# A change to a kernel

A Trainium2 kernel in Tile. Each change is traced through the code before it is run; then its result is given, and at the end why.

## The inputs

From the reference program:

~~~python
D_MODEL = 2048
BATCH = 1
SEQ = 256
DEPTH = 1
RWKV_WIDTH = D_MODEL // 2
RWKV_HEAD_DIM = 64
RWKV_HEADS = RWKV_WIDTH // RWKV_HEAD_DIM
DECAY_LORA = max(32, int(round(1.8 * RWKV_WIDTH ** 0.5 / 32)) * 32)
AAA_LORA = max(32, int(round(1.8 * RWKV_WIDTH ** 0.5 / 32)) * 32)
GATE_LORA = max(32, int(round(0.6 * RWKV_WIDTH ** 0.8 / 32)) * 32)
RWKV_COLS = 3 * RWKV_WIDTH + DECAY_LORA + AAA_LORA + GATE_LORA
RWKV_SPLITS = (RWKV_WIDTH, 2 * RWKV_WIDTH, 3 * RWKV_WIDTH,
               3 * RWKV_WIDTH + DECAY_LORA, 3 * RWKV_WIDTH + DECAY_LORA + AAA_LORA)
GN_EPS = 64e-5
L2_EPS = 1e-12
POOL_WIDTH = D_MODEL // 2
POOL_WINDOWS = (2, 4, 8, 16)
POOL_GROUPS = len(POOL_WINDOWS)
POOL_GROUP_DIM = POOL_WIDTH // POOL_GROUPS
IN_COLS = RWKV_COLS + POOL_WIDTH + 2 * D_MODEL
IN_SPLITS = (RWKV_COLS, RWKV_COLS + POOL_WIDTH, RWKV_COLS + POOL_WIDTH + D_MODEL)
D_FF = int(math.ceil(8 * D_MODEL / 3 / 256)) * 256
MACARON_WEIGHT = 0.5
NORM_EPS = 1e-6
def setup_inputs(seed: int = 0) -> dict:
    key = jax.random.key(seed)
    ks = iter(jax.random.split(key, 40))
    L, D, W = DEPTH, D_MODEL, RWKV_WIDTH
    def nrm(shape, scale):
        return jax.random.normal(next(ks), shape, jnp.float32) * scale
    def gain(shape):
        return 1.0 + nrm(shape, 0.1)
    return {
        'x': nrm((BATCH, SEQ, D), 1.0),
        'ln_ffn1_pre': gain((L, D)),
        'ln_ffn1_post': gain((L, D)),
        'ffn1_gate': nrm((L, D, D_FF), D ** -0.5),
        'ffn1_up': nrm((L, D, D_FF), D ** -0.5),
        'ffn1_down': nrm((L, D_FF, D), D_FF ** -0.5),
        'ln_mix_pre': gain((L, D)),
        'ln_mix_post': gain((L, D)),
        'w_in': nrm((L, D, IN_COLS), D ** -0.5),
        'rwkv_mu': jax.random.uniform(next(ks), (L, RWKV_COLS), jnp.float32),
        'rwkv_w0': jax.random.uniform(next(ks), (L, W), jnp.float32, -6.0, -0.5),
        'rwkv_w2': nrm((L, DECAY_LORA, W), 0.1),
        'rwkv_a0': nrm((L, W), 0.3),
        'rwkv_a2': nrm((L, AAA_LORA, W), 0.1),
        'rwkv_g2': nrm((L, GATE_LORA, W), GATE_LORA ** -0.5),
        'rwkv_k_k': 0.85 + nrm((L, W), 0.1),
        'rwkv_k_a': gain((L, W)),
        'rwkv_r_k': nrm((L, RWKV_HEADS, RWKV_HEAD_DIM), 0.1),
        'rwkv_gn_w': gain((L, W)),
        'rwkv_gn_b': nrm((L, W), 0.01),
        'w_proj_a': nrm((L, W, D), W ** -0.5),
        'pool_w': nrm((L, POOL_GROUPS, POOL_GROUP_DIM, POOL_GROUP_DIM), POOL_GROUP_DIM ** -0.5),
        'pool_scale': gain((L, POOL_WIDTH)),
        'w_proj_b': nrm((L, POOL_WIDTH, D), POOL_WIDTH ** -0.5),
        'w_out': nrm((L, D, D), D ** -0.5),
        'ln_ffn2_pre': gain((L, D)),
        'ln_ffn2_post': gain((L, D)),
        'ffn2_gate': nrm((L, D, D_FF), D ** -0.5),
        'ffn2_up': nrm((L, D, D_FF), D ** -0.5),
        'ffn2_down': nrm((L, D_FF, D), D_FF ** -0.5),
    }
def setup_inputs(seed=0):
    import zlib
    import numpy as np
    out = dict(_drawn_inputs(seed))
    spreads = {}
    factors = {'rwkv_w2': 3.902, 'rwkv_gn_b': 8.0}
    for name, (base, spread) in spreads.items():
        noise = np.random.default_rng([zlib.crc32(name.encode()), seed]).standard_normal(out[name].shape)
        drawn = base * np.exp(spread * noise) if base else spread * noise
        out[name] = jnp.asarray(drawn.astype(out[name].dtype))
    for name, factor in factors.items():
        out[name] = (out[name] * factor).astype(out[name].dtype)
    return out
~~~

## The kernel

This version passes the check below. Parts that the changes do not touch are left out, as marked.

~~~python
import heapq
import itertools
import math
from collections import deque
from contextlib import ExitStack
import concourse.bass as bass
import concourse.tile as tile
from concourse import mybir
from concourse.masks import make_identity
F32 = mybir.dt.float32
F32R = mybir.dt.float32r
AF = mybir.ActivationFunctionType
ALU = mybir.AluOpType
AX = mybir.AxisListType
PSUM = bass.MemoryType.PSUM
P = 128
D = 2048
S = 256
DFF = 5632
NKD = D // P
NKF = DFF // P
W = 1024
NKW = W // P
HD = 64
C = 64
NCH = S // C
RCOLS = 3360
POOL_WINDOWS = (2, 4, 8, 16)
NORM_EPS = 1e-6
GN_EPS = 64e-5
DECAY_C = math.exp(-0.5)
W32_BUFS = 4
WS_BUFS = 5
BOOST = 2000
MM, MC = 0.2265, 0.12
TT = 0.45
NUNITS = 33
STAG = 10
TRAIL = 16
AHEAD = (5.0, 6.0)
TURNS = [[4.2, 5.3, 6.4, 7.5], [5.3, 6.0, 6.7, 7.4]]
WARM = 12
TB = 4
# ... lines 44 to 49 stand in the diff
class Block:
    def __init__(s, tc, ctx):
        s.tc = tc
        s.nc = nc = tc.nc
# ... lines 54 to 60 stand in the diff
        s.tp = E(tc.tile_pool(name="tp", bufs=TB))
        s.sp = E(tc.tile_pool(name="sp", bufs=4))
        s.dp = E(tc.tile_pool(name="dp", bufs=1, space=bass.MemoryType.DRAM))
        s.pm = E(tc.tile_pool(name="pm", bufs=4, space=PSUM))
        s.pt = E(tc.tile_pool(name="pt", bufs=4, space=PSUM))
        s.ident = s.const([P, P], "ident")
        make_identity(nc, s.ident)
        s.mhalf = s.const([P, 16], "mhalf")
        nc.gpsimd.memset(s.mhalf, -0.5)
    def nm(s, p):
        s.n += 1
        return f"{p}_{s.n}"
    def const(s, shape, name, dt=F32):
        return s.cp.tile(list(shape), dt, tag=name, name=name)
    def unit(s, shape=(P, 1024), dt=F32, p="u"):
        return s.up.tile(list(shape), dt, tag="u", name=s.nm(p))
    def tmp(s, p="t"):
        return s.tp.tile([P, 512], F32, tag="t", name=s.nm(p))
    def rtmp(s, p="r"):
        return s.tp.tile([P, 256], F32, tag="r", name=s.nm(p), bufs=3)
    def small(s, w, tag, bufs=4):
        return s.sp.tile([P, w], F32, tag=tag, name=s.nm(tag), bufs=bufs)
    def psum(s, p="pt"):
        return s.pt.tile([P, 512], F32, tag="pt", name=s.nm(p))
    def at(s, t, fn):
        s.n += 1
        heapq.heappush(s.events, (t, s.n, fn))
    def run(s):
        E = mybir.EngineType
        with s.tc.manual_schedule(engines={E.PE, E.Activation, E.DVE}):
            while s.items or s.events:
                while s.events and (s.events[0][0] <= s.now or not s.items):
                    heapq.heappop(s.events)[2]()
                if s.items:
                    t, fn = s.items.popleft()
# ... lines 96 to 101 stand in the diff
        else:
            w32 = s.wp.tile([P, 1024], F32, tag="w32", name=s.nm("w32"), bufs=W32_BUFS)
        s.nc.sync.dma_start(out=w32[:, :n * cw].rearrange("p (k c) -> p k c", k=n),
                            in_=w[j * P:(j + n) * P, c0:c0 + cw]
                            .rearrange("(k p) c -> p k c", p=P))
        return w32
    def two(s, w32, j, n, cw, hold=False):
        if hold:
            wH, wL = s.unit(dt=F32R, p="kH"), s.unit(dt=F32R, p="kL")
        else:
            wH = s.wp.tile([P, 1024], F32R, tag="wH", name=s.nm("wH"), bufs=WS_BUFS)
            wL = s.wp.tile([P, 1024], F32R, tag="wL", name=s.nm("wL"), bufs=WS_BUFS)
        v, vH, vL = [t[:, :n * cw].rearrange("p (k c) -> p k c", k=n)
                     for t in (w32, wH, wL)]
        with s.tc.high_priority(offset=BOOST):
            s.nc.scalar.copy(vH, v)
            s.nc.vector.tensor_tensor(out=vL, in0=v, in1=vH.bitcast(F32), op=ALU.subtract)
        return [(j + i, vH[:, i], vL[:, i]) for i in range(n)]
    def load_w(s, w, k0, nk, c0, cw, hold=False):
        out = []
        step = max(1, 1024 // cw)
        for j in range(k0, k0 + nk, step):
            n = min(step, k0 + nk - j)
            out += s.two(s.get_w(w, j, n, c0, cw), j, n, cw, hold)
        return out
    def split_w(s, fill):
        w32 = s.wp.tile([P, 1024], F32, tag="w32", name=s.nm("w32"), bufs=W32_BUFS)
        wH = s.wp.tile([P, 1024], F32R, tag="wH", name=s.nm("wH"), bufs=WS_BUFS)
        wL = s.wp.tile([P, 1024], F32R, tag="wL", name=s.nm("wL"), bufs=WS_BUFS)
        fill(w32.rearrange("p (a b) -> p a b", a=2))
        s.nc.scalar.copy(wH, w32)
        s.nc.vector.tensor_tensor(out=wL, in0=w32, in1=wH.bitcast(F32), op=ALU.subtract)
        return [t.rearrange("p (a b) -> p a b", a=2) for t in (wH, wL)]
    def mm3(s, ps, aH, aL, bH, bL, start, stop):
        nc = s.nc
# ... lines 137 to 143 stand in the diff
            (wH, wL), (xH, xL) = ws[k], at(k)
            s.mm3(pss[h], xH[:, h * P:h * P + P], xL[:, h * P:h * P + P], wH, wL,
                  k == 0, k == KT - 1)
        def keep(tiles):
            ws.update((k, (wH, wL)) for k, wH, wL in tiles)
        def both(k0, k1):
            for k2 in range(k0, k1, 4):
                if k2 == 8:
                    s.soften()
                keep(s.load_w(w, k2, min(4, k1 - k2), c0, 512))
                for k in range(k2, min(k2 + 4, k1)):
                    do(k, 0)
# ... lines 156 to 163 stand in the diff
        if xs:
# ... lines 165 to 209 stand in the diff
        bank = {}
        for b in ("f0", "f1", "l0", "l1"):
            bank[b] = s.pm.tile([P, 512], F32, tag="mm", name=s.nm("mm"))
        for b in ("p1", "p5", "p6", "p7"):
            bank[b] = s.psum("ms")
        std = KT - K0
        left = dict(f0=std + n, f1=std, l0=std + n, l1=std + n, p1=n, p5=n, p6=n, p7=n)
        new = set(bank)
        def mul(b, x, wt):
            left[b] -= 1
            s.mm3(bank[b], *x, *wt, b in new, left[b] == 0)
            new.discard(b)
        def rows(k, h):
# ... lines 223 to 310 stand in the diff
        def get(k, n):
            w32[k] = (n, s.get_w(w, k, n, c0, 512, own=True))
        def split(k):
            n, t = w32[k]
            keep(s.two(t, k, n, 512))
        E = mybir.EngineType
        with s.tc.manual_schedule(engines={E.PE, E.Activation, E.DVE, E.SP}):
            ps = s.psum("warm")
            for _ in range(WARM):
                s.nc.tensor.transpose(ps[:, :P], s.ident, s.ident)
            load(0, 0)
            load(1, 0)
            load(None, None)
            get(0, 1)
            get(1, 1)
            get(2, 1)
            get(3, 1)
            for c in range(1, 4):
                load(0, c)
                get(4 * c, 2)
                load(1, c)
                get(4 * c + 2, 2)
            split(0)
            turn(0, 0)
            split(1)
            turn(1, 0)
            split(2)
            split(3)
            for k in range(KT):
                do(k, 0)
                do(k, 1)
                if k % 2 == 0 and k + 4 < KT:
                    turn(k // 2 % 2, k // 4 + 1)
                    split(k + 4)
# ... lines 345 to 348 left out
    def tok_g(s, w, c0, at, KT, evac):
        pss = [s.pm.tile([P, 512], F32, tag="mm", name=s.nm("mm")) for _ in range(2)]
        for k0 in range(0, KT, 4):
            for k, wH, wL in s.load_w(w, k0, min(4, KT - k0), c0, 512):
                xH, xL = at(k)
                for h in range(2):
                    s.mm3(pss[h], xH[:, h * P:h * P + P], xL[:, h * P:h * P + P], wH, wL,
                          k == 0, k == KT - 1)
                    yield 3 * MM
        with s.tc.high_priority(offset=BOOST):
            for h in range(2):
                evac(h, pss[h])
    def pair_g(s, w, cols, at, KT, kh, evacs):
        pss = [[s.pm.tile([P, 512], F32, tag="mm", name=s.nm("mm")) for _ in range(2)]
               for _ in cols]
        for k0, k1 in ((0, kh), (kh, KT)):
            for i, c0 in enumerate(cols):
                for k, wH, wL in s.load_w(w, k0, k1 - k0, c0, 512):
                    xH, xL = at(k)
# ... lines 368 to 375 left out
    def ch_g(s, w, c0, cw, at, KT, evac, kstep):
        blocks = [(b, min(P, cw - b)) for b in range(0, cw, P)]
        banks = [s.pm.tile([P, 512], F32, tag="mm", name=s.nm("mc"))
                 for _ in range(0, len(blocks), 2)]
        for k0 in range(0, KT, kstep):
            for k, wH, wL in s.load_w(w, k0, min(kstep, KT - k0), c0, cw):
                xH, xL = at(k)
                for i, (b, m) in enumerate(blocks):
                    o = banks[i // 2][:m, i % 2 * S:i % 2 * S + S]
                    h_, l_ = wH[:, b:b + m], wL[:, b:b + m]
                    one = k == 0 and i % 2 == 0
# ... lines 387 to 391 left out
        with s.tc.high_priority(offset=BOOST):
            evac([bk.rearrange("p (i t) -> p i t", i=2) for bk in banks])
    def rstd(s, ss, n, r):
        nc = s.nc
        t = s.small(1, "rt", bufs=2)
        nc.vector.tensor_reduce(out=t, in_=ss, axis=AX.X, op=ALU.add)
        t2 = s.small(1, "rt2", bufs=2)
        nc.vector.tensor_scalar(out=t2, in0=t, scalar1=1.0 / n, scalar2=NORM_EPS,
                                op0=ALU.mult, op1=ALU.add)
        nc.gpsimd.tensor_tensor(out=r, in0=t2, in1=s.mhalf[:, :1], op=ALU.pow)
    def new_T(s, nu):
        return [(s.unit((P, 4, S), F32R, "xH"), s.unit((P, 4, S), F32R, "xL"))
                for _ in range(nu)]
    @staticmethod
    def T_at(T):
        return lambda k: (T[k // 4][0][:, k % 4], T[k // 4][1][:, k % 4])
    def transpose_split(s, src, T, j, h, gT=None):
        nc = s.nc
        ps = s.psum("tr").rearrange("p (k t) -> p k t", k=4)
        for i in range(4):
            nc.tensor.transpose(ps[:, i], src[:, i * P:(i + 1) * P], s.ident)
        dH = T[j][0][:, :, h * P:h * P + P]
        dL = T[j][1][:, :, h * P:h * P + P]
        if gT is not None:
            gs = [gT[:, j * 4 + i:j * 4 + i + 1] for i in range(4)]
            for i, g in enumerate(gs):
                nc.scalar.activation(out=dH[:, i], in_=ps[:, i], func=AF.Copy, scale=g)
            for i, g in enumerate(gs):
                nc.vector.scalar_tensor_tensor(out=dL[:, i], in0=ps[:, i], scalar=g,
                                               in1=dH[:, i].bitcast(F32), op0=ALU.mult,
                                               op1=ALU.subtract)
            return
        nc.scalar.copy(dH, ps)
        nc.vector.tensor_tensor(out=dL, in0=ps, in1=dH.bitcast(F32), op=ALU.subtract)
    def turn(s, T1, h, src):
        s.nc.vector.transpose(out=T1[:, h * 512:h * 512 + 512], in_=src)
    def shuffle_split(s, T1, T, j):
        nc = s.nc
        x32 = s.unit((P, 4, S), F32, "x32")
        src = T1.rearrange("p (h k j c) -> p h k j c", h=2, k=4, j=4)
        dst = x32.rearrange("p k (h i c) -> p h k i c", h=2, i=4)
        for i in range(4):
            for q in range(4):
                nc.scalar.copy(dst[q * 32:q * 32 + 32, :, :, i],
                               src[i * 32:i * 32 + 32, :, :, q])
# ... lines 437 to 442 stand in the diff
        nc = s.nc
        hT, sm = [], []
        at = s.T_at(uT)
        nb = NKF // 4
# ... lines 447 to 453 stand in the diff
                sg = s.tmp("sg")
                nc.scalar.activation(out=sg, in_=ps, func=AF.Sigmoid, scale=rs[h])
                nc.vector.scalar_tensor_tensor(out=sg, in0=ps, scalar=rs[h], in1=sg,
                                               op0=ALU.mult, op1=ALU.mult)
                sig[h] = sg
            def ev_u(h, ps):
# ... lines 460 to 492 stand in the diff
            t = s.tmp("rb")
            s.nc.vector.tensor_copy(t[:, :P], rs[h].to_broadcast([P, P]))
            ps = s.psum("rb")
            s.nc.tensor.transpose(ps[:, :P], t[:, :P], s.ident)
            s.nc.scalar.copy(out[:, h * P:h * P + P], ps[:, :P])
    def normed(s, uT, rs):
        nc = s.nc
        V = nc.vector
        rb = s.rtmp("rsb")
        s.spread(rs, rb)
        nT = s.new_T(len(uT))
        fl = lambda t: t.rearrange("p k t -> p (k t)")
        for (uH, uL), (nH, nL) in zip(uT, nT):
            x = s.unit((P, 4, S), F32, "nx")
            V.tensor_tensor(out=fl(x), in0=fl(uH).bitcast(F32), in1=fl(uL).bitcast(F32),
                            op=ALU.add)
            V.tensor_tensor(out=x, in0=x, in1=rb.unsqueeze(1).to_broadcast([P, 4, S]),
                            op=ALU.mult)
            nc.scalar.copy(fl(nH), fl(x))
            V.tensor_tensor(out=fl(nL), in0=fl(x), in1=fl(nH).bitcast(F32), op=ALU.subtract)
        return nT
    def soften(s):
        while s.soft:
            s.soft.pop(0)()
    def post(s, wd, at, KT, gpost, fac, resid, emit, reload, hT=None, sm=None):
        nc = s.nc
        gb = [s.unit(p="gb") for _ in range(2)]
        fg = [[s.unit(p="fg") for _ in range(2)] for _ in range(2)]
        ss = [s.small(4, "ss") for _ in range(2)]
        def cc_(u, c):
            return u[c // 2][:, (c % 2) * 512:(c % 2) * 512 + 512]
        part = [None, None]
        kf = 1.0 / (D * fac ** 2)
        late = 0.7 if hT else 0.0
        def ev_of(c):
            def ev(h, ps):
                if h == 0 and c % 2 == 0:
                    nc.gpsimd.dma_start(out=gb[c // 2], in_=gpost[c * 512:c * 512 + 1024]
                                        .partition_broadcast(P))
                def scale():
                    nc.vector.tensor_tensor(out=cc_(fg[h], c), in0=ps, in1=cc_(gb, c),
                                            op=ALU.mult)
                s.sumsq(ps, ss[h][:, c:c + 1])
                if c < 3:
                    scale()
                if c == 2 and h == 0:
                    reload()
                if c == 2:
                    p = s.small(1, "rt", bufs=2)
                    nc.vector.tensor_reduce(out=p, in_=ss[h][:, :3], axis=AX.X, op=ALU.add)
                    part[h] = s.small(1, "rp", bufs=2)
                    nc.vector.tensor_scalar(out=part[h], in0=p, scalar1=kf,
                                            scalar2=NORM_EPS / fac ** 2, op0=ALU.mult,
                                            op1=ALU.add)
                if c == 3:
                    end = s.now + late
                    r = s.small(1, "rs", bufs=8)
                    s.at(end + 0.9, lambda: (norm(h, r), scale()))
                    for q in range(4):
                        s.at(end + 1.7 + 0.7 * q, lambda q=q: out(h, q, r, end))
            def norm(h, r):
                r2 = s.small(1, "rt2", bufs=2)
                nc.vector.tensor_scalar(out=r2, in0=ss[h][:, 3:4], scalar1=kf,
                                        scalar2=part[h], op0=ALU.mult, op1=ALU.add)
                nc.gpsimd.tensor_tensor(out=r, in0=r2, in1=s.mhalf[:, :1], op=ALU.pow)
            def out(h, q, r, end):
                o = cc_(fg[h], q)
                nc.vector.scalar_tensor_tensor(out=o, in0=o, scalar=r, in1=resid(h, q),
                                               op0=ALU.mult, op1=ALU.add)
                emit(h, q, o, end + TURNS[h][q])
            return ev
        if hT:
# ... lines 565 to 571 stand in the diff
    def next_pre(s, gT):
        uT = s.new_T(4)
        ss = [s.small(4, "ss2") for _ in range(2)]
        rs = [s.small(1, "rs", bufs=8) for _ in range(2)]
        def emit(h, c, ap, at=None):
            def turn():
                s.transpose_split(ap, uT, c, h, gT())
                s.now += TT
            def stat():
                s.sumsq(ap, ss[h][:, c:c + 1])
                if c == 3:
                    s.rstd(ss[h], D, rs[h])
            s.late.append(stat)
            if at is None:
                turn()
            else:
                s.at(at, turn)
        return uT, rs, emit
    def setup_mixer(s, prm):
        nc = s.nc
        s.col = {}
        def load_rows(rows, name):
            n = sum(r for _, r in rows)
            t = s.unit((P, 1024), F32, name)
            nc.gpsimd.memset(t[:, :P], 0.0)
            o = 0
            offs = []
            for nme, r in rows:
                offs.append((nme, o, r))
                if nme == "mu":
# ... lines 602 to 606 left out
                    continue
# ... lines 608 to 610 left out
            ps = s.psum("pr")
# ... lines 612 to 658 left out
    def mixer(s, prm, uT, rs, resid, emit, gpost, reload):
        nc = s.nc
        w_in = prm["w_in"]
        at = s.T_at(uT)
        s.rsb = s.const([P, S], "rsb")
        sgb0 = s.unit((P, 2, 512), F32, "sgb0")
        def ev_sig(dst):
            def ev(h, ps):
                nc.scalar.activation(out=dst(h), in_=ps, func=AF.Sigmoid, scale=rs[h])
# ... lines 668 to 681 left out
        def ev_l(banks):
# ... lines 683 to 702 left out
        def z_g(hf, part=0):
            for nme, zc in ((("k", 1), ("v", 2), ("r", 0)), (("k", 1),),
                            (("v", 2), ("r", 0)))[part]:
                z[hf][nme] = s.unit((P, 4, S), F32, "z" + nme)
                for b in range(2):
                    c0 = zc * W + hf * 512 + b * 256
# ... lines 709 to 719 left out
        def gb_g(c):
            sg = sgb[c] = [s.tmp("sgb"), s.tmp("sgb")]
            yield from s.tok_g(w_in, GB + c * 512, at, NKD, ev_sig(lambda h: sg[h]))
        def pb_g(c):
            sg = sgb[c]
# ... lines 725 to 743 left out
        def ga_g(c):
            sg = s.unit((P, 2, 512), F32, "sga")
# ... lines 746 to 751 left out
        def ev_pa(c):
            def ev(h, ps):
                if h == 0:
                    mbs[c] = s.unit((P, 2, 512), F32, "mb")
                    nc.gpsimd.dma_start(out=mbs[c], in_=msp[c])
                sg = sga[c][:, h]
                nc.vector.tensor_tensor(out=sg, in0=ps, in1=sg, op=ALU.mult)
                nc.vector.tensor_tensor(out=sg, in0=sg, in1=mbs[c][:, h], op=ALU.add)
                s.transpose_split(sg, mT, c, h)
            return ev
        pair = s.pair_g(prm["w_proj_a"], (0, 512), at_a, NKW, 4, (ev_pa(0), ev_pa(1)))
# ... lines 763 to 797 left out
        for _ in pair:
# ... lines 799 to 802 left out
    def pool_window(s, g, win, at, w_in, mxT):
        nc = s.nc
        def ev_b(banks):
# ... lines 806 to 808 left out
            for i in range(2):
                zp = s.zb[:, i]
                cur = zp
                st = 1
# ... lines 813 to 834 left out
    def pool_mix(s, g, mxT, pool_w, pT):
        nc = s.nc
        yb = s.unit((P, 2, 2, S), F32R, "yb")
        def ev(banks):
            for i in range(2):
                ps = banks[0][:, i]
                sc = s.col["pool_scale"][:, 2 * g + i:2 * g + i + 1]
                nc.scalar.activation(out=yb[:, 0, i], in_=ps, func=AF.Copy, scale=sc)
                nc.vector.scalar_tensor_tensor(out=yb[:, 1, i], in0=ps, scalar=sc,
                                               in1=yb[:, 0, i].bitcast(F32),
                                               op0=ALU.mult, op1=ALU.subtract)
# ... lines 846 to 848 left out
    def rwkv(s, hf, z, lz, prm, yH, yL):
        nc = s.nc
        V, A, G, T = nc.vector, nc.scalar, nc.gpsimd, nc.tensor
# ... lines 852 to 866 left out
        fl = lambda t: t.rearrange("p i t -> p (i t)")
# ... lines 868 to 879 left out
        kk = reg(3, 4, S)
# ... lines 881 to 900 left out
        one = s.mask[:, 1, C - 1:].to_broadcast([P, C])
# ... lines 902 to 909 left out
        E, O = slice(0, 64), slice(64, 128)
# ... lines 911 to 919 left out
        ps = s.psum("pn")
# ... lines 921 to 925 left out
        V.tensor_scalar(out=n1, in0=ps[:, :16], scalar1=1e-24, scalar2=None, op0=ALU.max)
        n2 = s.small(16, "n2", bufs=1)
        G.tensor_tensor(out=n2, in0=n1, in1=s.mhalf, op=ALU.pow)
        nb = reg(9, 16, 64)
# ... lines 930 to 935 left out
        for pr in range(2):
            yield 3
            pss = []
# ... lines 939 to 961 left out
        V.tensor_tensor(out=fl(k2), in0=fl(k2), in1=fl(k), op=ALU.mult)
# ... lines 963 to 970 left out
        V.tensor_tensor(out=fl(a), in0=fl(kk), in1=fl(a), op=ALU.mult)
# ... lines 972 to 1032 left out
        wt = reg(3, 32, 32)
        tw = s.R[0][:, :512].rearrange("p (s t) -> p s t", s=16)
        V.transpose(out=wt, in_=Xd.unsqueeze(2).to_broadcast([P, 32, 2, 16]))
# ... lines 1036 to 1045 left out
        tt = reg(7, 16, C)
# ... lines 1047 to 1049 left out
        V.transpose(out=t11, in_=tw)
        V.transpose(out=td, in_=t11.rearrange("p s g -> p g s"))
# ... lines 1052 to 1058 left out
        ps = s.psum("pM").rearrange("p (g t) -> p g t", g=16)
# ... lines 1060 to 1067 left out
        ps = s.psum("pX").rearrange("p (g t) -> p g t", g=16)
# ... lines 1069 to 1083 left out
        for c in range(NCH):
# ... lines 1085 to 1104 left out
            if c < NCH - 1:
# ... lines 1106 to 1110 left out
                st = s.rtmp("st").rearrange("p (i t) -> p i t", i=4)
# ... lines 1112 to 1125 left out
            s1 = s.small(4, "g1", bufs=2)
# ... lines 1127 to 1133 left out
            s2 = s.small(4, "g2", bufs=2)
# ... lines 1135 to 1137 left out
            s3 = s.small(4, "g3", bufs=2)
# ... lines 1139 to 1168 left out
def kernel_body(tc, x, ln_ffn1_pre, ln_ffn1_post, ffn1_gate, ffn1_up, ffn1_down,
# ... lines 1170 to 1180 left out
    with ExitStack() as ctx:
        s = Block(tc, ctx)
        xs = [[s.unit(p="x") for _ in range(2)] for _ in range(2)]
# ... lines 1184 to 1187 left out
        uT, rs, pre = s.next_pre(lambda: g1)
        def load(h, c):
            if h is None:
                nc.sync.dma_start(out=gr, in_=ln_ffn1_pre[0].rearrange("(k p) -> k p", p=P))
                ps = s.psum("pg1")
                nc.tensor.transpose(ps[:, :16], gr, s.ident[:16, :16])
                nc.vector.tensor_copy(g1, ps[:, :16])
                return
            (nc.sync if c else nc.scalar).dma_start(
                out=at_tok(xs)(h, c), in_=x[0, h * P:h * P + P, c * 512:c * 512 + 512])
        def turn(h, c):
            pre(h, c, at_tok(xs)(h, c))
# ... lines 1200 to 1234 left out
def kernel(**inputs):
# ... lines 1236 to 1242 left out
    for name in _INS:
        a = _np.ascontiguousarray(inputs[name])
        arrays[f"in_{name}_dram"] = a
        args.append(nc.dram_tensor(f"in_{name}_dram", a.shape, _mybir.dt.from_np(a.dtype),
                                   kind="ExternalInput").ap())
    for i, (shape, dtype) in enumerate(_OUTS):
        dt = _mybir.dt.from_np(_np.dtype(dtype))
        args.append(nc.dram_tensor(f"out_{i}_dram", shape, dt, kind="ExternalOutput").ap())
# ... lines 1251 to 1255 left out
~~~

## The check

Each version is built for the chip and then run in the instruction-level simulator with its race detector on. The run must end, and the outputs must be finite and agree with the reference within bounds. A version can fail by a data race, a semaphore race, a deadlock, NaN or inf, wrong values, a read of memory that it has not written, or a refusal by the build. The simulator fills memory that was never written with NaN and refuses most reads of bytes that still belong to an earlier tile. Tile gives a tile its slot at its first write; tiles of one tag take their slots in the order in which the code first writes them, while other ready work may be reordered; a deadlock over slots is found when the kernel is built.

## Change 1, to the kernel above

~~~diff
--- before.py
+++ after.py
@@ -44,6 +44,7 @@
 NQ = 6
 QUADS = {False: ((7, 11, 15), (3, 6, 9)), True: ((2, 5, 8, 11, 14), (1,))}
 FAST = range(2, 10)
+LOOK = 7.0
 ROWS = [("ln_mix_pre", 16), ("ln_ffn2_pre", 16), ("mu", 26), ("w0", 8), ("a0", 8),
         ("k_k", 8), ("k_a", 8)]
 ROWS2 = [("r_k", 8), ("gn_w", 8), ("gn_b", 8), ("pool_scale", 8)]
@@ -54,7 +55,7 @@
         E = ctx.enter_context
         s.n = 0
         s.late, s.after, s.items, s.events, s.now = [], [], deque(), [], 0.0
-        s.soft = []
+        s.soft, s.clk = [], 0.0
         s.cp = E(tc.tile_pool(name="cp", bufs=1))
         s.wp = E(tc.tile_pool(name="wp", bufs=3))
         s.up = E(tc.tile_pool(name="up", bufs=NUNITS))
@@ -96,6 +97,10 @@
                     fn()
                     s.now += t
             s.stats()
+        s.now = s.clk = 0.0
+    def put(s, t, fn):
+        s.items.append((t, fn))
+        s.clk += t
     def get_w(s, w, j, n, c0, cw, own=False):
         if own:
             w32 = s.unit(p="w32")
@@ -137,7 +142,7 @@
         nc.tensor.matmul(ps, aH, bH, start=start, stop=False)
         nc.tensor.matmul(ps, aH, bL, start=False, stop=False)
         nc.tensor.matmul(ps, aL, bH, start=False, stop=stop)
-    def gemm_tok(s, w, c0, at, KT, evac, lead=False, trail=False, xs=None):
+    def gemm_tok(s, w, c0, at, KT, evac, lead=False, trail=False, xs=None, hold=False):
         pss = [s.pm.tile([P, 512], F32, tag="mm", name=s.nm("mm")) for _ in range(2)]
         ws = {}
         def do(k, h):
@@ -156,8 +161,7 @@
                     do(k, 1)
         if trail:
             both(0, KT - TRAIL)
-            s.now = 0.0
-            s.by_half(w, c0, KT - TRAIL, KT, 0.0, AHEAD[0], do, keep,
+            s.by_half(w, c0, KT - TRAIL, KT, s.clk, AHEAD[0], do, keep,
                       lambda h: evac(h, pss[h]))
             return
         k0 = 0
@@ -165,45 +169,78 @@
             s.head(w, c0, KT, do, keep, xs)
             k0 = KT
         elif lead:
-            s.by_half(w, c0, 0, STAG, sum(t for t, _ in s.items), AHEAD[1], do, keep)
+            s.by_half(w, c0, 0, STAG, s.clk, AHEAD[1], do, keep)
             s.run()
             k0 = STAG
         both(k0, KT)
+        if hold:
+            for h in range(2):
+                s.at(0.3 + 1.6 * h, lambda h=h: evac(h, pss[h]))
+            return
         with s.tc.high_priority(offset=BOOST):
             for h in range(2):
                 evac(h, pss[h])
+    def gemm_at(s, w, c0, at, KT, evac):
+        pss = [s.pm.tile([P, 512], F32, tag="mm", name=s.nm("mm")) for _ in range(2)]
+        ws = {}
+        def load(k):
+            ws.update((i, (wH, wL)) for i, wH, wL in s.load_w(w, k, 2, c0, 512))
+        def do(k):
+            for h in range(2):
+                (wH, wL), (xH, xL) = ws[k], at(k)
+                s.mm3(pss[h], xH[:, h * P:h * P + P], xL[:, h * P:h * P + P], wH, wL,
+                      k == 0, k == KT - 1)
+        for k in range(0, KT, 2):
+            s.at(s.clk - LOOK, lambda k=k: load(k))
+            s.put(6 * MM, lambda k=k: do(k))
+            s.put(6 * MM, lambda k=k: do(k + 1))
+        for h in range(2):
+            s.at(s.clk + 0.3 + 1.6 * h, lambda h=h: evac(h, pss[h]))
     def by_half(s, w, c0, k0, k1, start, ahead, do, keep, done=None):
         for k in range(k0, k1, 2):
             s.at(start + (k - k0) * 3 * MM - ahead,
                  lambda k=k: keep(s.load_w(w, k, 2, c0, 512, k - k0 >= STAG)))
         for h in range(2):
             for k in range(k0, k1):
-                s.items.append((3 * MM, lambda k=k, h=h: do(k, h)))
+                s.put(3 * MM, lambda k=k, h=h: do(k, h))
             if done:
-                s.items.append((0, lambda h=h: done(h)))
-    def sums(s, T, out):
+                s.put(0, lambda h=h: done(h))
+    def sums(s, T, out, when=None):
         nc = s.nc
         V = nc.vector
-        xH, xL = T[len(out) // 2]
-        x = s.unit((P, 2, 2, S), F32, "sx")
+        tt = {}
         fl = lambda t: t.rearrange("p a b t -> p (a b t)")
-        V.tensor_tensor(out=fl(x), in0=xH.bitcast(F32).rearrange("p k t -> p (k t)"),
-                        in1=xL.bitcast(F32).rearrange("p k t -> p (k t)"), op=ALU.add)
-        a11, a21 = x[:, :, 0, :P], x[:, :, 0, P:]
-        a12, a22 = x[:, :, 1, :P], x[:, :, 1, P:]
-        f = s.unit((P, 4, 2, P), F32, "sf")
-        V.scalar_tensor_tensor(out=f[:, 0], in0=a21, scalar=-1.0, in1=a22, op0=ALU.mult,
-                               op1=ALU.subtract)
-        V.scalar_tensor_tensor(out=f[:, 1], in0=f[:, 0], scalar=-1.0, in1=a11,
-                               op0=ALU.mult, op1=ALU.subtract)
-        V.tensor_tensor(out=f[:, 2], in0=a11, in1=a21, op=ALU.subtract)
-        V.tensor_tensor(out=f[:, 3], in0=a12, in1=f[:, 1], op=ALU.subtract)
-        fH, fL = [s.unit((P, 4, 2, P), F32R, n_) for n_ in ("sH", "sL")]
-        nc.scalar.copy(fl(fH), fl(f))
-        V.tensor_tensor(out=fl(fL), in0=fl(f), in1=fl(fH).bitcast(F32), op=ALU.subtract)
-        for i in range(2):
-            out.append([(fH[:, m, i], fL[:, m, i]) for m in range(4)])
-    def seven(s, wf, cf, wl, cl, at, KT, T, sm, n, spots, ev_first, ev_last, trail=False):
+        def first():
+            xH, xL = T[len(out) // 2]
+            x = tt["x"] = s.unit((P, 2, 2, S), F32, "sx")
+            V.tensor_tensor(out=fl(x), in0=xH.bitcast(F32).rearrange("p k t -> p (k t)"),
+                            in1=xL.bitcast(F32).rearrange("p k t -> p (k t)"), op=ALU.add)
+        def second():
+            x = tt["x"]
+            a11, a21 = x[:, :, 0, :P], x[:, :, 0, P:]
+            a12, a22 = x[:, :, 1, :P], x[:, :, 1, P:]
+            f = tt["f"] = s.unit((P, 4, 2, P), F32, "sf")
+            V.scalar_tensor_tensor(out=f[:, 0], in0=a21, scalar=-1.0, in1=a22, op0=ALU.mult,
+                                   op1=ALU.subtract)
+            V.scalar_tensor_tensor(out=f[:, 1], in0=f[:, 0], scalar=-1.0, in1=a11,
+                                   op0=ALU.mult, op1=ALU.subtract)
+            V.tensor_tensor(out=f[:, 2], in0=a11, in1=a21, op=ALU.subtract)
+            V.tensor_tensor(out=f[:, 3], in0=a12, in1=f[:, 1], op=ALU.subtract)
+        def third():
+            tt["H"], tt["L"] = [s.unit((P, 4, 2, P), F32R, n_) for n_ in ("sH", "sL")]
+            nc.scalar.copy(fl(tt["H"]), fl(tt["f"]))
+        def fourth():
+            f, fH, fL = tt["f"], tt["H"], tt["L"]
+            V.tensor_tensor(out=fl(fL), in0=fl(f), in1=fl(fH).bitcast(F32), op=ALU.subtract)
+            for i in range(2):
+                out.append([(fH[:, m, i], fL[:, m, i]) for m in range(4)])
+        for i, fn in enumerate((first, second, third, fourth)):
+            if when is None:
+                fn()
+            else:
+                s.at(when + 1.7 * i, fn)
+    def seven(s, wf, cf, wl, cl, at, KT, T, sm, n, spots, ev_first, ev_last, trail=False,
+              have=2):
         nc = s.nc
         V = nc.vector
         K0 = 2 * n
@@ -223,88 +260,95 @@
             xH, xL = at(k)
             return xH[:, h * P:h * P + P], xL[:, h * P:h * P + P]
         ws = {}
-        since = [0]
         def keep(tiles):
             ws.update((k, (wH, wL)) for k, wH, wL in tiles)
         def pair(k, w, c0, b):
-            keep(s.load_w(w, k, 2, c0, 512))
-            since[0] += 1
-            if since[0] == 2 and len(sm) == n - left["p1"] < n:
-                s.sums(T, sm)
-            for i in range(2):
-                for h in range(2):
-                    mul(f"{b}{h}", rows(k + i, h), ws[k + i])
+            s.at(s.clk - LOOK, lambda: keep(s.load_w(w, k, 2, c0, 512)))
+            def do():
+                for i in range(2):
+                    for h in range(2):
+                        mul(f"{b}{h}", rows(k + i, h), ws[k + i])
+            s.put(12 * MM, do)
         def quad(q):
             k = 2 * q
-            va, vb = [s.wp.tile([P, 1024], F32, tag="w32", name=s.nm("w32"), bufs=W32_BUFS)
-                      .rearrange("p (a c) -> p a c", a=2) for _ in range(2)]
-            for dst, kk, w, c0 in ((va[:, 0], k, wl, cl), (vb[:, 0], k, wf, cf),
-                                   (va[:, 1], k + 1, wf, cf), (vb[:, 1], k + 1, wl, cl)):
-                nc.sync.dma_start(out=dst, in_=w[kk * P:kk * P + P, c0:c0 + 512])
-            t13 = s.unit((P, 2, 512), F32, "t13")
-            t24 = s.unit((P, 2, 512), F32, "t24")
-            with s.tc.high_priority(offset=BOOST):
-                V.tensor_tensor(out=t13, in0=va,
-                                in1=vb[:, :1].to_broadcast([P, 2, 512]), op=ALU.subtract)
-                V.tensor_tensor(out=t24[:, 0], in0=va[:, 0], in1=t13[:, 1], op=ALU.add)
-                V.tensor_tensor(out=t24[:, 1], in0=vb[:, 1], in1=t24[:, 0], op=ALU.subtract)
-            def split(v, m):
+            v, x = {}, {}
+            t = s.clk - LOOK
+            def get():
+                va, vb = [s.wp.tile([P, 1024], F32, tag="w32", name=s.nm("w32"),
+                                    bufs=W32_BUFS).rearrange("p (a c) -> p a c", a=2)
+                          for _ in range(2)]
+                for dst, kk, w, c0 in ((va[:, 0], k, wl, cl), (vb[:, 0], k, wf, cf),
+                                       (va[:, 1], k + 1, wf, cf), (vb[:, 1], k + 1, wl, cl)):
+                    nc.sync.dma_start(out=dst, in_=w[kk * P:kk * P + P, c0:c0 + 512])
+                v.update(a=va, b=vb[:, 1:], t13=s.unit((P, 2, 512), F32, "t13"),
+                         t24=s.unit((P, 2, 512), F32, "t24"), b0=vb[:, :1])
+            def t13():
+                V.tensor_tensor(out=v["t13"], in0=v["a"],
+                                in1=v["b0"].to_broadcast([P, 2, 512]), op=ALU.subtract)
+            def t24():
+                o = v["t24"]
+                V.tensor_tensor(out=o[:, 0], in0=v["a"][:, 0], in1=v["t13"][:, 1], op=ALU.add)
+                V.tensor_tensor(out=o[:, 1], in0=v["b"][:, 0], in1=o[:, 0], op=ALU.subtract)
+            def split(n_, m):
                 wH = s.wp.tile([P, 1024], F32R, tag="wH", name=s.nm("wH"), bufs=WS_BUFS)
                 wL = s.wp.tile([P, 1024], F32R, tag="wL", name=s.nm("wL"), bufs=WS_BUFS)
                 H, L = [t_[:, :m * 512].rearrange("p (a c) -> p a c", a=m) for t_ in (wH, wL)]
-                with s.tc.high_priority(offset=BOOST):
-                    nc.scalar.copy(H, v)
-                    V.tensor_tensor(out=L, in0=v, in1=H.bitcast(F32), op=ALU.subtract)
-                return [(H[:, i], L[:, i]) for i in range(m)]
-            s1, s2, s3, s4 = sm[q]
-            b11, b22 = split(va, 2)
-            mul("p1", rows(k, 0), b11)
-            mul("f0", s4, b22)
-            b21, = split(vb[:, 1:], 1)
-            mul("l0", rows(k + 1, 0), b21)
-            t1, t3 = split(t13, 2)
-            mul("p5", s1, t1)
-            mul("p7", s3, t3)
-            t2, t4 = split(t24, 2)
-            mul("p6", s2, t2)
-            mul("l1", rows(k + 1, 1), t4)
-            since[0] = 0
-        q = iter(range(n))
-        stop = KT - (TRAIL if trail else 0)
-        for i, k in enumerate(range(K0, KT, 2)):
-            pair(k, wf, cf, "f")
-            if i == 4:
-                s.soften()
-            if i in spots[0]:
-                quad(next(q))
-        tiles = list(range(K0, stop, 2))
-        u = [s.tmp("u") for _ in range(4)]
+                nc.scalar.copy(H, v[n_])
+                V.tensor_tensor(out=L, in0=v[n_], in1=H.bitcast(F32), op=ALU.subtract)
+                x[n_] = [(H[:, i], L[:, i]) for i in range(m)]
+            for dt, fn in ((-0.01, get), (0, lambda: split("a", 2)), (0.7, t13),
+                           (1.36, lambda: split("b", 1)), (2.04, lambda: split("t13", 2)),
+                           (2.05, t24), (3.4, lambda: split("t24", 2))):
+                s.at(t + dt, fn)
+            S_ = lambda i: sm[q][i - 1]
+            s.put(6 * MM, lambda: (mul("p1", rows(k, 0), x["a"][0]),
+                                   mul("f0", S_(4), x["a"][1])))
+            s.put(3 * MM, lambda: mul("l0", rows(k + 1, 0), x["b"][0]))
+            s.put(6 * MM, lambda: (mul("p5", S_(1), x["t13"][0]),
+                                   mul("p7", S_(3), x["t13"][1])))
+            s.put(6 * MM, lambda: (mul("p6", S_(2), x["t24"][0]),
+                                   mul("l1", rows(k + 1, 1), x["t24"][1])))
+        u = []
         def merge():
-            with s.tc.high_priority(offset=BOOST):
+            m = s.clk
+            def start():
+                u.extend(s.tmp("u") for _ in range(4))
                 nc.scalar.copy(u[0], bank["p1"])
-                for o, b, i in ((1, "p6", 0), (2, "p7", 1), (3, "p5", 2), (1, "p5", 1),
-                                (1, "f0", 1), (3, "f1", 3)):
-                    V.tensor_tensor(out=u[o], in0=bank[b], in1=u[i], op=ALU.add)
-                ev_first(0, u[1], bank["p1"])
-                ev_first(1, u[3], bank["p6"])
+            def add(o, b, i):
+                V.tensor_tensor(out=u[o], in0=bank[b], in1=u[i], op=ALU.add)
+            s.at(m + 0.2, start)
+            for j, a in enumerate(((1, "p6", 0), (2, "p7", 1), (3, "p5", 2), (1, "p5", 1),
+                                   (1, "f0", 1), (3, "f1", 3))):
+                s.at(m + 1 + 0.9 * j, lambda a=a: add(*a))
+            s.at(m + 5.6, lambda: ev_first(0, u[1], bank["p1"]))
+            s.at(m + 6.4, lambda: ev_first(1, u[3], bank["p6"]))
         def finish(h):
             o = u[2 * h]
             V.tensor_tensor(out=o, in0=bank[f"l{h}"], in1=o, op=ALU.add)
             ev_last(h, o)
-        for i, k in enumerate(tiles):
-            pair(k, wl, cl, "l")
-            if i in spots[1]:
-                quad(next(q))
-                if left["p1"] == 0:
-                    merge()
-        if not trail:
-            with s.tc.high_priority(offset=BOOST):
-                finish(0)
-                finish(1)
+        q = 0
+        pend = have
+        stop = KT - (TRAIL if trail else 0)
+        for part, w, c0, b in ((0, wf, cf, "f"), (1, wl, cl, "l")):
+            since = 9
+            for i, k in enumerate(range(K0, stop if part else KT, 2)):
+                pair(k, w, c0, b)
+                since += 1
+                if since == 2 and pend < n and pend == q:
+                    s.sums(T, sm, s.clk - 3)
+                    pend += 2
+                if i in spots[part]:
+                    quad(q)
+                    q += 1
+                    since = 0
+                    if q == n:
+                        merge()
+        if trail:
+            s.by_half(wl, cl, stop, KT, s.clk, AHEAD[0],
+                      lambda k, h: mul(f"l{h}", rows(k, h), ws[k]), keep, finish)
             return
-        s.now = 0.0
-        s.by_half(wl, cl, stop, KT, 0.0, AHEAD[0],
-                  lambda k, h: mul(f"l{h}", rows(k, h), ws[k]), keep, finish)
+        for h in range(2):
+            s.at(s.clk + 0.3 + 2.1 * h, lambda h=h: finish(h))
     def head(s, w, c0, KT, do, keep, xs):
         load, turn = xs
         w32 = {}
@@ -437,6 +481,25 @@
         dH, dL = T[j]
         nc.scalar.copy(dH, x32)
         nc.vector.tensor_tensor(out=dL, in0=x32, in1=dH.bitcast(F32), op=ALU.subtract)
+    def carry_at(s, T1, T, t):
+        nc = s.nc
+        x = []
+        src = T1.rearrange("p (h k j c) -> p h k j c", h=2, k=4, j=4)
+        def one(i, q):
+            if not x:
+                x.append(s.unit((P, 4, S), F32, "x32"))
+            dst = x[0].rearrange("p k (h i c) -> p h k i c", h=2, i=4)
+            nc.scalar.copy(dst[q * 32:q * 32 + 32, :, :, i], src[i * 32:i * 32 + 32, :, :, q])
+        def high():
+            T.extend(s.new_T(1))
+            nc.scalar.copy(T[-1][0], x[0])
+        def low():
+            dH, dL = T[-1]
+            nc.vector.tensor_tensor(out=dL, in0=x[0], in1=dH.bitcast(F32), op=ALU.subtract)
+        for n in range(16):
+            s.at(t + 0.9 * n, lambda n=n: one(n // 4, n % 4))
+        s.at(t + 15, high)
+        s.at(t + 16.5, low)
     def sumsq(s, src, acc):
         s.nc.scalar.activation(out=s.rtmp("junk").bitcast(mybir.dt.bfloat16), in_=src, func=AF.Square, accum_out=acc)
     def ffn(s, wg, wu, wd, uT, rs, gpost, resid, emit, reload, xs=None):
@@ -447,7 +510,8 @@
         def carry(T1, b):
             hT.extend(s.new_T(1))
             s.shuffle_split(T1, hT, b)
-        for b in range(nb):
+        st = {}
+        def block(b):
             sig = [None, None]
             T1 = s.unit(p="T1")
             def ev_g(h, ps):
@@ -460,33 +524,46 @@
                 nc.vector.scalar_tensor_tensor(out=sig[h], in0=ps, scalar=rs[h], in1=sig[h],
                                                op0=ALU.mult, op1=ALU.mult)
                 s.turn(T1, h, sig[h])
-                if h == 1:
-                    s.soft.append(lambda T1=T1, b=b: carry(T1, b))
+                if h == 1 and b == 0:
+                    s.soft.append(lambda T1=T1: carry(T1, 0))
             def ev_f(h, u, free):
                 nc.scalar.activation(out=free, in_=u, func=AF.Sigmoid)
-                nc.vector.tensor_tensor(out=u, in0=u, in1=free, op=ALU.mult)
                 sig[h] = u
+                s.at(s.now + 1.2, lambda: nc.vector.tensor_tensor(
+                    out=u, in0=u, in1=free, op=ALU.mult))
             def ev_l(h, o):
                 nc.vector.tensor_tensor(out=o, in0=o, in1=sig[h], op=ALU.mult)
                 s.turn(T1, h, o)
-                if h == 1:
-                    s.soft.append(lambda T1=T1, b=b: carry(T1, b))
+            def ev_gm(h, ps):
+                sg = s.tmp("sg")
+                nc.scalar.activation(out=sg, in_=ps, func=AF.Sigmoid)
+                sig[h] = sg
+                s.at(s.now + 1.2, lambda: nc.vector.tensor_tensor(
+                    out=sg, in0=ps, in1=sg, op=ALU.mult))
+            if b > 1:
+                s.carry_at(*st["T1"], s.clk + 5)
+            st["T1"] = (T1, hT)
+            if b > 1:
+                nT, su = st["nT"], st["su"]
             if b in FAST:
                 s.seven(wg, b * 512, wu, b * 512, s.T_at(nT), NKD, nT, su, 2, ((3,), (1,)),
                         ev_f, ev_l)
-                continue
+                return
             if b > 1:
-                rs = [1.0, 1.0]
-                at = s.T_at(nT)
+                s.gemm_at(wg, b * 512, s.T_at(nT), NKD, ev_gm)
+                s.sums(hT, sm, s.clk + 8)
+                s.gemm_at(wu, b * 512, s.T_at(nT), NKD, ev_l)
+                return
             s.gemm_tok(wg, b * 512, at, NKD, ev_g, lead=(b == 0), xs=xs if b == 0 else None)
-            if b == nb - 1:
-                s.sums(hT, sm)
-            s.gemm_tok(wu, b * 512, at, NKD, ev_u)
+            s.gemm_tok(wu, b * 512, at, NKD, ev_u, hold=(b == 1))
             while s.after:
                 s.after.pop(0)()
             if b == 0:
-                nT, su = s.normed(uT, rs), []
-                s.sums(nT, su)
+                st["nT"], st["su"] = s.normed(uT, rs), []
+                s.sums(st["nT"], st["su"])
+        for b in range(nb):
+            block(b)
+        s.carry_at(*st["T1"], s.clk + 5)
         s.post(wd, s.T_at(hT), NKF, gpost, 0.5, resid, emit, reload, hT, sm)
     def spread(s, rs, out):
         for h in range(2):
@@ -565,7 +642,7 @@
             for c in (0, 2):
                 ev = ev_of(c)
                 s.seven(wd, c * 512, wd, c * 512 + 512, at, KT, hT, sm, NQ, QUADS[c == 2],
-                        lambda h, u, _: ev(h, u), ev_of(c + 1), c == 2)
+                        lambda h, u, _: ev(h, u), ev_of(c + 1), c == 2, 2 if c == 0 else NQ)
             return
         for c in range(4):
             s.gemm_tok(wd, c * 512, at, KT, ev_of(c), trail=(c == 3))
~~~

### Trace

1. Hunks in order.
 - `LOOK = 7.0` is new, and `s.clk` is initialised beside `s.soft`.
 - `run` ends with `s.now = s.clk = 0.0`. `put` appends an item and advances `clk`.
 - `gemm_tok`: `s.now = 0.0` is deleted from the trail branch, starts come from `s.clk`, and `hold` turns the evacuation into events at 0.3 and 1.9.
 - `gemm_at` is new: loads are events at `clk - LOOK`, matmuls are items, evacuations are events at `clk + 0.3 + 1.6h`. It uses tags "mm", "wH", "wL" and "w32".
 - `by_half` uses `put`. `sums` may be split into four events.
 - `seven`: pairs and quads become items; loads, splits, merge and finish become events. `soften` and `s.now = 0.0` are deleted.
 - `carry_at` is new: 16 scalar copies, then the high and low parts, as events.
 - `ffn`: `block(b)` is new, blocks 2 to 10 are deferred, and `ev_gm` is new. `post` passes `have`.

2. Names in `block`. `nT, su` are set from `st` for b > 1, and `st["nT"]` is written in block 0 before any read. `rs` and `at` are no longer rebound, and blocks above 1 use `T_at(nT)` with unscaled evacuations, which suits a normalised input. `st["T1"]` of block b-1 is passed to `carry_at` before it is overwritten. hT[0] comes from `soft` in block 1's `both` at `k2 == 8`, and hT[1..10] from `carry_at` in order. No name is missing.

3. Operands of block 10. `ev_l(h, ps)` makes DVE write fp32 into PSUM with one PSUM input (`o`) and one SBUF input (`sig[h]`), then transposes from PSUM into T1. The Trainium skill's PSUM page allows VectorE 4-byte PSUM writes and one PSUM tensor input. `ev_f` makes ScalarE write fp32 into bank p1 or p6, which is legal too.

4. Banks between two fast blocks. With n = 2 and K0 = 4 there are six pairs per part, with quads after f pair 3 and l pair 1. Let m be the clock at `merge` and E the block's end; four l pairs follow the merge, so E = m + 4·12·0.2265 = m + 10.87. The last merge event is about m + 7.6, before E, so the f slots are free when the next f0 starts. The next l0 is first written in a quad at about E + 10.9, after `finish(1)` at E + 2.4. On the nominal clock the "mm" and "pt" rings close.

5. `sums` in `post`, c = 0: spots are (7,11,15) and (3,6,9). sm starts with two entries from block 10's `sums(hT, sm, s.clk + 8)`. After i = 11, q = 2. At i = 13 `since == 2` and `pend == q`, so hT[1] is queued at clk - 3 and its last part runs at clk + 2.1. The quad after i = 15 starts 5.4 later. Part 1 repeats this with q = 4 at i = 5, where the last part still precedes the quad after i = 6 by 0.6. With c = 2, `have` is NQ and sm is complete. This closes on the nominal clock.

6. Does the nominal clock hold? Every evacuation is now placed relative to items only by `s.events[0][0] <= s.now`. An event at clk + 0.3 is sure to keep its nominal place after the last item if `s.now` equals the sum of the executed items. So `s.now` should be 0 when the first deferred item is popped, given that `s.clk` starts at 0.

7. Writers of `s.now`: `__init__` (0.0), `run` (adds, then resets), and `next_pre.emit`'s `turn`: `s.now += TT`. For ffn1, `gemm_tok` is called with `xs`, so `s.head` runs instead of the `lead` path that calls `s.run()`. In `head`, `turn(h, c)` calls `pre(h, c, at_tok(xs)(h, c))` without `at`; `if at is None: turn()` runs at once and adds 0.45.

8. Count in `head`: `turn(0, 0)` and `turn(1, 0)`, then one for each even k with k + 4 < 16, that is k = 0,2,4,6,8,10. Eight turns give `s.now` = 3.6. `head` emits directly and uses no `put`, so `s.clk` stays 0. Before the change the offset was harmless, because the trail branches wrote `s.now = 0.0` before queuing. Both of those lines are deleted, and `run`'s reset comes only at its end. The end of `head` and the contents of `s.after` are left out; no printed line resets `now` on this path.

9. Block 2 with `now` = executed + 3.6, where executed is the item time so far:
 - `start` is at m + 0.2. After the last quad's first item, executed = m - 15·0.2265 = m - 3.40 and now = m + 0.2025. p1 is already complete, so this read is right.
 - `add(1, "p6", 0)` is at m + 1. It needs executed ≥ m - 2.6. After item two, executed = m - 2.718 and now = m + 0.88, too early. After item three, executed = m - 1.36 and now = m + 2.24, so the add is emitted. Item four holds `mul("p6", S_(2), x["t24"][0])`. The add therefore reads p6 with only the first quad's product.
 - `add(2, "p7", 1)` at m + 1.9 is emitted at the same point; p7 finished in item three, so only p6 is short here.
 - `finish(0)` is at E + 0.3. It needs executed ≥ E - 3.3. After the second-last l pair, executed = E - 2.718 and now = E + 0.88. It is emitted before the last pair, so bank l0 lacks k = 14 and 15.
 - `finish(1)` at E + 2.4 needs executed ≥ E - 1.2, so it follows the last pair.

10. Does tracking repair this order? Tile orders a read against the writes traced before it and makes later matmuls wait for the reader. `manual_schedule` keeps the emitted order on PE, Activation and DVE. On the hardware the early read therefore gets a defined but partial sum. It is not a race, and since p6 and l0 already hold earlier products, it is not a read of unwritten bytes. The skill's PSUM page says that hardware allows a synchronised read of a partial sum inside an accumulation group.

11. Later trips: nothing takes the 3.6 off before `run` ends, so blocks 3 to 9 repeat both losses. In block 10, `gemm_at`'s evacuation of h = 0 at clk + 0.3 is emitted about 3.3 early, and its last two k steps (1.36 each) are missed. The `post` merges are hit likewise. Events keep their heap order among themselves, so `carry_at` at clk + 5 still follows `finish(1)` at + 2.4. ffn2 goes through `lead` and `run`, which zeroes both clocks, so only ffn1 suffers.

12. Could the early loads stall first? Loads and splits run up to 10.6 ahead, while wH and wL have five slots. ACT then waits for PE to free an older slot; that PE item needs only earlier splits and banks whose evacuations were emitted earlier. No cycle shows in the printed lines.

13. Ranking: the certain fault on the printed path is the 3.6 offset, whose partial reads lose one p6 product and two of sixteen k tiles on half the tokens in most ffn1 blocks. On the hardware the values would stay finite and the error would be far above rounding. The residual doubt is a reset of `now` in lines left out. The forecast is wrong values.

Verdict before the run: it gives wrong values (chance of passing: 27 in 100).

### Result

The version deadlocked.

~~~text
DeadlockException: Deadlock detected!
Tile w32_1817_5274 (needed by I-5276, InstDMACopy from kernel.py::282) is waiting for a slot of tag 'w32' of pool 'wp' (bufs=4); all of that tag's slots are held by w32_1804_5198, w32_1807_5216, w32_1810_5234, w32_1813_5252.
Tile xr_33_118 (needed by I-5174, InstDMACopy from kernel.py::1284) is waiting for a slot of tag 'u' of pool 'up' (bufs=33); all of that tag's slots are held by fg_782_1102, gb_780_1100, sH_1613_4241, sH_1703_4708, sH_1756_4963, sL_1614_4242, sL_1704_4709, sL_1757_4964, xH_1050_1338, xH_1119_1692, xH_1188_2046, xH_1257_2400, xH_1326_2754, xH_1395_3108, xH_1464_3462, xH_1533_3816, xH_157_777, xH_1590_4140, xH_1658_4497, xL_1051_1339, xL_1120_1693, xL_1189_2047, xL_1258_2401, xL_1327_2755, xL_1396_3109, xL_1465_3463, xL_1534_3817, xL_158_778, xL_1591_4141, xL_1659_4498, xr_30_115, xr_31_116, xr_ [cut]
If the tiles on a line above must be live at the same time, raise bufs= for their tag or give some of them another tag.
  line 1328, in kernel: with _tile.TileContext(nc, schedule_with_timeline_sim=True) as tc:
~~~

## Trying a fix

The second line of the message shows `xr_33` needing a 34th slot of tag 'u'. Before the cut stand 22 `xH`/`xL`, six `sH`/`sL`, one `gb`, one `fg`, `xr_30` and `xr_31`; `xr_32` is likely what is cut. With `sm` and all of `hT` live, this is the merge at c = 0, yet only c == 2 calls `reload()`. In `post`, `lambda h, u, _: ev(h, u)` looks `ev` up when called. The change defers `merge`, so both merges find `ev_of(2)`. The next `fg` write queues behind `xr_33`, DVE stops, and the `w32` line follows. Each lambda must bind its own `ev`; more slots would keep the wrong evacuation. The other deferred closures printed bind their values or use names that are not rebound before they run. The 3.6 offset of steps 6 to 9 must go too: reset `now` after `head`.

~~~diff
--- before.py
+++ after.py
@@ -168,4 +168,5 @@
         if xs:
             s.head(w, c0, KT, do, keep, xs)
+            s.now = 0.0
             k0 = KT
         elif lead:
@@ -643,5 +644,6 @@
                 ev = ev_of(c)
                 s.seven(wd, c * 512, wd, c * 512 + 512, at, KT, hT, sm, NQ, QUADS[c == 2],
-                        lambda h, u, _: ev(h, u), ev_of(c + 1), c == 2, 2 if c == 0 else NQ)
+                        lambda h, u, _, ev=ev: ev(h, u), ev_of(c + 1), c == 2,
+                        2 if c == 0 else NQ)
             return
         for c in range(4):
~~~

With `ev` bound, c = 0 fills column 0 and `reload()` waits for the merge at c = 2, where `sm` and `hT[0..2]` are past their last use. Counting 22 + 6 + one `gb` + two `fg` + `t13` and `t24` gives at most 33 live units in `post` before the merge at c = 2, no more than the slots. The reset makes `now` start with `clk`, so evacuations follow their items. The risk is in the mixer lines left out, which the build that deadlocked had not got through. A pass is likelier than not. Chance of passing: 77 in 100.

The patched version passed the check.

The run confirms that the two edits together pass; the patched version was not run on a chip. Binding `ev` cures the fault by restoring each merge's own evacuation, and gives up no part of the change. `post` could also pass a callable built from `ev_of(c)`. No run tested the reset alone: that `now` would otherwise stay at 3.6 rests on the left-out end of `head`, so it is not proven. It could also stand at the start of `run`.

## Why change 1 failed

The deciding rules are Python's closure binding, which shows in the code, and the check's rule that tiles of one tag take slots in the order of their first writes. Before the change `merge` called `ev_first` inside the `seven` call, while `ev` was still that pass's own callback. That protected the unchanged lambda, and kept `reload()` after the last use of the six sums tiles.

On a chip. The build stops while the instructions are being ordered, so no program exists and nothing reaches a chip.

The trace in hindsight. No step visited the unchanged `lambda h, u, _: ev(h, u)` printed in the last hunk beside the new `have` argument. Step 5 traced `post` for c = 0, but only the timing of `sums`. The loop `for c in (0, 2):` with `ev = ev_of(c)`, read together with `s.at(m + 5.6, lambda: ev_first(0, u[1], bank["p1"]))`, showed the rebinding.

Step 6's "Every evacuation" is too wide: in the trail branches `by_half` queues `done` as an item with `s.put(0, lambda h=h: done(h))`, so those evacuations keep their place whatever `now` holds. Step 12's "No cycle shows" looked at wH, wL and the banks, never at the 33 units. Step 11's "The `post` merges are hit likewise" missed that the c = 0 merge also runs the wrong callback.

The 3.6 offset of steps 6 to 9 recounts correctly from the printed lines (eight turns of 0.45), and the patched version resets `now` after `head`. Its effect on values was never run alone, since the build stopped first. Step 13 therefore ranked the faults wrongly: a deadlock in the build is met before any wrong value.

To carry over. When calls are moved into queued events, check each closure passed into the deferred code for any variable of an enclosing scope that is rebound before the queue runs, even where the lambda itself is unchanged. Then recount the pool slots at the point where the deferred call now allocates.
